# A change to a kernel

A Trainium2 kernel in raw Bass. Each change is traced through the code before it is run; then its result is given, and at the end why.

## The inputs

From the reference program:

~~~python
D_MODEL = 1024
BATCH = 1
SEQ = 256
DEPTH = 2
HY_WIDTH = 768
HY_EMB = 33
HY_FFN = 64
HY_FAST_DECAY_PCT = 0.3
HY_SLOW_DECAY_PCT = 1.5
HY_TARGET = 1e-2
HEAD_DIM = 64
ATT_GROUPS = ((128, 1), (512, 4), (2048, 16))
HEADS_PER_GROUP = 4
N_HEADS = HEADS_PER_GROUP * len(ATT_GROUPS)
ATT_WIDTH = N_HEADS * HEAD_DIM
ATT_OUT = HEADS_PER_GROUP * HEAD_DIM
ROPE_THETA = 10000.0
N_BRANCHES = 2
IN_SPLITS = (3 * HY_WIDTH, ATT_WIDTH, ATT_WIDTH, ATT_WIDTH, D_MODEL, D_MODEL)
IN_COLS = sum(IN_SPLITS)
N_EXPERTS = 16
N_GROUPS = 4
EXPERTS_PER_GROUP = N_EXPERTS // N_GROUPS
TOP_K = 2
D_EXPERT = 512
NORM_EPS = 1e-6
MASK_VALUE = -1e30
kernel_name = "hybrid_hyena_dilated_attn_grouped_moe_encoder"
_drawn_inputs = setup_inputs
def setup_inputs(seed: int = 0) -> dict:
    key = jax.random.key(seed)
    ks = iter(jax.random.split(key, 32))
    def nrm(shape, scale):
        return jax.random.normal(next(ks), shape, jnp.float32) * scale
    D, E, F = D_MODEL, N_EXPERTS, D_EXPERT
    C3 = 3 * HY_WIDTH
    return {
        "x": nrm((BATCH, SEQ, D), 1.0),
        "c": nrm((BATCH, D), 1.0),
        "norm1_g": 1.0 + nrm((DEPTH, D), 0.02),
        "norm2_g": 1.0 + nrm((DEPTH, D), 0.02),
        "w_ada": nrm((DEPTH, D, 6 * D), D ** -0.5),
        "b_ada": nrm((DEPTH, 6 * D), 0.02),
        "w_in": nrm((DEPTH, D, IN_COLS), D ** -0.5),
        "w_sc": nrm((DEPTH, 3, C3), 3 ** -0.5),
        "b_sc": nrm((DEPTH, C3), 0.02),
        "hf_w1": nrm((DEPTH, HY_EMB, HY_FFN), HY_EMB ** -0.5),
        "hf_b1": nrm((DEPTH, HY_FFN), 0.1),
        "hf_w2": nrm((DEPTH, HY_FFN, HY_FFN), HY_FFN ** -0.5),
        "hf_b2": nrm((DEPTH, HY_FFN), 0.1),
        "hf_w3": nrm((DEPTH, HY_FFN, HY_FFN), HY_FFN ** -0.5),
        "hf_b3": nrm((DEPTH, HY_FFN), 0.1),
        "hf_w4": nrm((DEPTH, HY_FFN, 2 * HY_WIDTH), 0.01),
        "hf_freq": 1.0 + nrm((DEPTH, HY_FFN), 0.01),
        "hy_bias": nrm((DEPTH, HY_WIDTH), 0.5),
        "w_br_h": nrm((DEPTH, HY_WIDTH, D), HY_WIDTH ** -0.5),
        "w_br_a": nrm((DEPTH, ATT_OUT, D), ATT_OUT ** -0.5),
        "w_out": nrm((DEPTH, D, D), D ** -0.5),
        "router_w": nrm((D, E), D ** -0.5),
        "router_bias": nrm((E,), 0.01),
        "moe_w1": nrm((DEPTH, E, D, F), D ** -0.5),
        "moe_w3": nrm((DEPTH, E, D, F), D ** -0.5),
        "moe_w2": nrm((DEPTH, E, F, D), F ** -0.5),
        "final_g": 1.0 + nrm((D,), 0.02),
    }
def setup_inputs(seed=0):
    import zlib
    import numpy as np
    out = dict(_drawn_inputs(seed))
    spreads = {}
    factors = {'hf_freq': 8.0, 'final_g': 2.796}
    for name, (base, spread) in spreads.items():
        noise = np.random.default_rng([zlib.crc32(name.encode()), seed]).standard_normal(out[name].shape)
        drawn = base * np.exp(spread * noise) if base else spread * noise
        out[name] = __import__('jax').numpy.asarray(drawn.astype(out[name].dtype))
    for name, factor in factors.items():
        out[name] = (out[name] * factor).astype(out[name].dtype)
    return out
~~~

## The kernel

This version passes the check below. Parts that the changes do not touch are left out, as marked.

~~~python
from contextlib import ExitStack
import numpy as np
import concourse.bass as bass
from concourse import mybir
F32 = mybir.dt.float32
I32 = mybir.dt.int32
ALU = mybir.AluOpType
ACT = mybir.ActivationFunctionType
AX = mybir.AxisListType
P = 128
D = 1024
SEQ = 256
DEPTH = 2
NT = SEQ // P
ND = D // P
HY = 768
NH_CH = HY // P
NSC = 3 * NH_CH
EMB = 33
FFN = 64
HD = 64
HALF = HD // 2
GROUPS = 3
# ... lines 24 to 33 left out
EPS = 1e-6
NEG = -1e30
CAP = 64
EXTRA = SEQ // CAP - 1
PAIRS = NE // 2
W = 512
HW2 = HY // 2
# ... lines 41 to 46 stand in the diff
N_BLOCKS = N_HEAD + BPP * PAIRS
RING = 6
PER_SLOT = N_BLOCKS // RING
assert N_BLOCKS % RING == 0 and N_HEAD % RING == 0
C_ID = 0
C_CT = C_ID + P
C_ST = C_CT + NT * SEQ
C_IC = C_ST + NT * SEQ
C_IS = C_IC + NT * SEQ
C_COS = C_IS + NT * SEQ
C_SIN = C_COS + SEQ
# ... lines 58 to 62 left out
C_ALL = C_DESC + NE
# ... lines 64 to 66 left out
R_BSC = R_WSC + 3 * NSC
R_HYB = R_BSC + NSC
# ... lines 69 to 77 left out
def constants():
    f64 = np.float64
    tab = np.zeros((P, C_ALL), f64)
    tab[:, C_ID:C_ID + P] = np.eye(P)
# ... lines 82 to 88 left out
    for t in range(NT):
        rows = slice(t * P, (t + 1) * P)
        tab[:, C_CT + t * SEQ:C_CT + (t + 1) * SEQ] = cos[rows]
        tab[:, C_ST + t * SEQ:C_ST + (t + 1) * SEQ] = sin[rows]
        tab[:, C_IC + t * SEQ:C_IC + (t + 1) * SEQ] = (cos * wt).T[rows] / (2 * SEQ)
        tab[:, C_IS + t * SEQ:C_IS + (t + 1) * SEQ] = (sin * wt).T[rows] / (2 * SEQ)
# ... lines 95 to 97 left out
    tab[:, C_COS:C_COS + SEQ] = np.tile(np.cos(ang), (P // HALF, 1))
    tab[:, C_SIN:C_SIN + SEQ] = -np.tile(np.sin(ang), (P // HALF, 1))
    tab[:, C_SIN + SEQ:C_SIN + 2 * SEQ] = np.tile(np.sin(ang), (P // HALF, 1))
    for t in range(NT):
        q = t * P + np.arange(P)
        tab[:, C_MASK + t * SEQ:C_MASK + (t + 1) * SEQ] = np.where(np.abs(q[:, None] - tok[None, :]) <= RADIUS, 0, NEG)
    for n, dil in enumerate(DILATION[1:]):
        q = np.arange(P)
        c = C_MASK + (NT + n) * SEQ
        tab[:, c:c + SEQ] = np.where((q[:, None] - tok[None, :]) % dil == 0, 0, NEG)
    tab[:, C_TRI:C_TRI + P] = np.triu(np.ones((P, P)), 1)
    tab[:, C_ONE:C_ONE + P] = 1.0
    tab[:, C_IOTA:C_IOTA + CAP] = np.arange(CAP)
    tab[:, C_DESC:C_DESC + NE] = NE - np.arange(NE)
    t = np.linspace(0.0, 1.0, SEQ, dtype=f32).astype(f64)
    deltas = np.linspace(np.log(1e-2) / 1.5, np.log(1e-2) / 0.3, HY, dtype=f32).astype(f64)
# ... lines 114 to 116 left out
    decay = np.stack([dec.reshape(NT, P, HY), dec_b.reshape(NT, P, HY)]).transpose(2, 0, 1, 3)
# ... lines 118 to 121 left out
    return (tab.astype(f32), np.ascontiguousarray(decay.astype(f32)), np.ascontiguousarray(zz.T.astype(f32)))
def trunk_kernel(nc, t, out):
    with ExitStack() as ctx:
# ... lines 125 to 131 left out
        xn = sb("xn", [P, NT, D])
        hT = sb("hT", [P, ND, SEQ])
        g1b = sb("g1b", [P, D])
        g2b = sb("g2b", [P, D])
        Kr = sb("Kr", [P, 2, HY])
        Ks = sb("Ks", [P, 2, HY])
        KX = sb("KX", [P, HY])
        x0T = sb("x0T", [P, NH_CH, SEQ])
        zvT = sb("zvT", [P, NH_CH, SEQ])
# ... lines 141 to 145 left out
        hrow = sb("hrow", [4, FFN])
        vT = sb("vT", [P, R_ALL])
        bT = sb("bT", [P, 6 * ND])
        hvT = sb("hvT", [FFN, 4])
        modT = sb("modT", [P, 6 * ND])
        A1 = sb("A1", [P, ND])
        A2 = sb("A2", [P, ND])
        hw1 = sb("hw1", [EMB, FFN])
        hw2 = sb("hw2", [FFN, FFN])
        hw3 = sb("hw3", [FFN, FFN])
        ss = sb("ss", [P, NT])
        rs = sb("rs", [P, NT])
        eps = sb("eps", [P, 1])
# ... lines 159 to 162 left out
        AREA = 6656
        area = sb("area", [P, AREA])
        cut = [0]
        def region(size):
            a = area[:, cut[0]:cut[0] + size]
            cut[0] += size
# ... lines 169 to 180 stand in the diff
        vv = region(NT * HY).rearrange("p (t n) -> p t n", t=NT)
        qm = xn[:, :, :].rearrange("p t d -> p (t d)").rearrange("p (x h n) -> p x h n", x=2, h=HPG)
        sm_0 = region(2 * SEQ).rearrange("p (t n) -> p t n", t=NT)
        tmp = region(2 * SEQ)
        sm = [sm_0, tmp.rearrange("p (t n) -> p t n", t=NT)]
        acc = area[:, cut[0]:cut[0] + 2 * W].rearrange("p (b n) -> p b n", b=2)
        pT = region(2 * SEQ).rearrange("p (t n) -> p t n", t=NT)
        yat = region(NT * GW).rearrange("p (t n) -> p t n", t=NT)
        cut[0] = 0
        ztok = region(NT * HY).rearrange("p (t c) -> p t c", t=NT)
        Yr = region(2 * HY).rearrange("p (m c) -> p m c", m=2)
        Ys = region(2 * HY).rearrange("p (m c) -> p m c", m=2)
        ct = [region(HW2) for _ in range(4)]
        cut[0] = 0
        merged = region(NT * D).rearrange("p (t d) -> p t d", t=NT)
        mT = xn[:, :, :].rearrange("p t d -> p (t d)").rearrange("p (k n) -> p k n", k=ND)
        sg = region(2 * NT * W).rearrange("p (b t n) -> p b t n", b=2, t=NT)
        mtmp = region(W)
        cut[0] = 0
        yacc = region(NT * D).rearrange("p (t d) -> p t d", t=NT)
        hg = hT[:, :, 0:P]
        hg_x = hT[:, :, P:2 * P]
        sel = region(NT * P).rearrange("p (t s) -> p t s", t=NT)
        selg = region(NT * P).rearrange("p (t s) -> p t s", t=NT)
        selT = region(SEQ)
        sil = region(FE)
        act = region(FE)
        actT = region(FE).rearrange("p (f s) -> p f s", f=NF)
        yS = region(D)
        posc = region(NT * 2).rearrange("p (t j) -> p t j", t=NT)
        gatec = region(NT * 2).rearrange("p (t j) -> p t j", t=NT)
        rt_at = cut[0]
        rt = [region(NT * NE) for _ in range(13)]
# ... lines 214 to 219 left out
        Krf = Kr[:, :, :].rearrange("p m c -> p (m c)")
# ... lines 221 to 224 left out
        sel_x = KX[:, 0:NT * P].rearrange("p (t s) -> p t s", t=NT)
        selg_x = KX[:, NT * P:2 * NT * P].rearrange("p (t s) -> p t s", t=NT)
# ... lines 227 to 229 left out
        bank = [ctx.enter_context(nc.psum_tensor(f"bank{i}", [P, 512], F32)) for i in range(8)]
        ident = cst[:, C_ID:C_ID + P]
        ctab = cst[:, C_CT:C_CT + NT * SEQ].rearrange("p (t f) -> p t f", t=NT)
        stab = cst[:, C_ST:C_ST + NT * SEQ].rearrange("p (t f) -> p t f", t=NT)
# ... lines 234 to 248 left out
        s_filter = sem("s_filter")
# ... lines 250 to 254 left out
        a_chain = sem("a_chain")
# ... lines 256 to 266 left out
        v_fu = sem("v_fu")
        a_fh = sem("a_fh")
        p_kt = sem("p_kt")
        v_kt = sem("v_kt")
        p_ks = sem("p_ks")
        a_ks = sem("a_ks")
        v_kx = sem("v_kx")
        a_sq = sem("a_sq")
        v_xn = sem("v_xn")
        p_tr = sem("p_tr")
        v_hT = sem("v_hT")
        p_u = sem("p_u")
        a_u = sem("a_u")
        v_u = sem("v_u")
# ... lines 281 to 316 left out
        v_layer = sem("v_layer")
# ... lines 318 to 322 left out
        def skip(eng, signals, at, times):
            for name, k in signals.items():
                at.wait_before(eng, name)
                eng.sem_inc(at.s[name], times * k)
        def first_credit(eng, signals):
            for sems in (main, ovf):
                for name in signals:
                    eng.sem_inc(sems[name], CREDIT)
# ... lines 331 to 345 left out
        stream = [("ada", b) for b in range(N_EARLY)]
        for c in range(NSC):
            if c % 4 == 3:
                stream.append(("in", c // 4))
            if c % 2 and c // 2 < N_ADA - N_EARLY:
                stream.append(("ada", N_EARLY + c // 2))
        stream += [("in", b) for b in range(NSC // 4, IN_A)]
# ... lines 353 to 358 stand in the diff
        block = ctx.enter_context(nc.Block())
        @block.sync
        def _(sp):
            sp.sem_inc(slots_free, RING)
            sp.wait_ge(s_start, 16 * N_START)
            sp.wait_ge(s_small, 16 * N_SMALL)
            with sp.Fori(0, DEPTH) as L:
                def load(n, dst, src):
                    sp.wait_ge(slots_free, L * N_BLOCKS + (n + 1))
                    sp.dma_start(dst, src).then_inc(slot_in[n % RING], 16)
                for n, (kind, b) in enumerate(stream):
                    if n == N_EARLY:
                        sp.wait_ge(s_filter, (L + 1) * 32)
                        sp.sem_inc(s_settled, 1)
# ... lines 373 to 378 left out
                    else:
                        src = {"ada": t["w_ada"], "in": t["w_in"], "out": t["w_out"]}[kind]
                        load(n, ring[n % RING][:, :].rearrange("p (k f) -> p k f", f=W),
                             src[L, :, b * W:(b + 1) * W].rearrange("(k p) f -> p k f", p=P))
# ... lines 383 to 391 left out
        def _(pool):
            with pool.Fori(0, DEPTH) as L:
# ... lines 394 to 410 left out
                for dst, src in loads:
                    pool.dma_start(dst, src).then_inc(s_small, 16)
                pool.wait_ge(v_layer, L + 1)
                settle(pool)
                pool.dma_start(decay, t["decay"]).then_inc(s_filter, 16)
                pool.dma_start(hw4, t["hf_w4"][L, :, :]).then_inc(s_filter, 16)
# ... lines 417 to 424 stand in the diff
                pool.wait_ge(p_br, (L + 1) * 8)
            pool.wait_ge(s_out, 16 * NT)
        @block.tensor
        def _(pe):
            def mm(dst, lhsT, rhs, start, stop):
                return pe.matmul(dst, lhsT, rhs, start=start, stop=stop, skip_group_check=True)
# ... lines 431 to 434 left out
            def free_after(done, value, n=1):
                pe.wait_ge(done, value)
                pe.sem_inc(slots_free, n)
            with pe.Fori(0, DEPTH) as L:
# ... lines 439 to 444 left out
                pe.wait_ge(v_layer, L + 1)
                pe.transpose(bank[6][:, 0:R_ALL], vrow[0:R_ALL, :], ident[0:R_ALL, 0:R_ALL])
                pe.transpose(bank[6][:, P:P + 6 * ND], brow[:, :], ident[0:6 * ND, 0:6 * ND])
                pe.transpose(bank[6][0:FFN, 2 * P:2 * P + 4], hrow[:, :], ident[0:4, 0:4]).then_inc(p_vec, 1)
                def ada_post(n):
                    pe.wait_ge(v_ada, L * N_ADA + n + 1)
                    if n // 2 in (2, 5):
# ... lines 452 to 454 left out
                        mm(bank[7][:, :], ones, acc[:, n % 2, :], True, True).then_inc(p_mod, 1)
                    else:
                        for j in range(4):
                            last = mm(bank[6][:, n * 4 + j:n * 4 + j + 1], acc[:, n % 2, j * P:(j + 1) * P],
                                      ones[:, 0:1], True, True)
                        last.then_inc(p_mod, 1)
                def ada(n):
# ... lines 462 to 464 left out
                    for h in range(2):
                        for j in range(4):
                            k = h * 4 + j
                            last = mm(bank[4 + n % 2][32 * j:32 * j + 32, :], cpad[:, k, :], w[:, k, :], h == 0, h == 1)
# ... lines 469 to 471 left out
                mm(bank[7][0:FFN, 0:SEQ], hw1[:, :], zpos[0:EMB, :], True, True).then_inc(p_fil, 1)
                ada(0)
                ada(1)
                for s, w in ((1, hw2), (2, hw3)):
                    pe.wait_ge(a_fh, L * 3 + s)
                    settle(pe)
                    mm(bank[7][0:FFN, 0:SEQ], w[:, :], fh[0:FFN, :], True, True).then_inc(p_fil, 1)
                    ada_post(2 * s - 2)
                    if s == 1:
                        ada(2)
                        ada_post(1)
# ... lines 483 to 516 stand in the diff
                        for tt in range(NT):
                            last = pe.transpose(bank[k // 2][:, (k % 2) * SEQ + tt * P:(k % 2) * SEQ + (tt + 1) * P],
# ... lines 519 to 546 stand in the diff
                    w = block_of("in", b)
                    if g >= 2:
                        pe.wait_ge(v_qk, L * 6 + g - 1)
                    for xx in range(2):
                        for k in range(ND):
                            for hh in range(HPG):
                                a = o + hh * HD + xx * HALF
                                last = mm(bank[4 + g % 2][hh * HALF:(hh + 1) * HALF, xx * SEQ:(xx + 1) * SEQ],
                                          w[:, k, a:a + HALF], hT[:, k, :], k == 0, k == ND - 1)
# ... lines 556 to 560 left out
                for tt in range(NT):
                    for half in range(2):
                        b, o, n = (7, GW, GW) if half == 0 else (8, 0, W)
                        w = block_of("in", b)
                        for k in range(ND):
                            last = mm(bank[6 + half][:, 0:n], hT[:, k, tt * P:(tt + 1) * P], w[:, k, o:o + n],
                                      k == 0, k == ND - 1)
                        last.then_inc(p_v, 1)
# ... lines 569 to 574 stand in the diff
                def scores(h):
                    g = h // HPG
                    pe.wait_ge(v_qm, L * GROUPS + g + 1)
                    if h >= 2:
                        pe.wait_ge(v_s, L * HEADS + h - 1)
                    for qt in range(NT):
                        for xx in range(2):
                            last = mm(bank[h % 2][:, qt * SEQ:(qt + 1) * SEQ], qm[:, xx, h % HPG, qt * P:(qt + 1) * P],
# ... lines 583 to 593 left out
                def values(h):
                    pe.wait_ge(a_pt, L * HEADS + h + 1)
                    for qt in range(NT):
                        for kt in range(NT):
                            last = mm(bank[4 + 2 * qt + h // 8][:, (h % 8) * HD:(h % 8 + 1) * HD],
# ... lines 599 to 615 left out
                for tt in range(NT):
                    for half in range(2):
                        for j in range(3):
                            c = half * 3 + j
                            last = pe.transpose(bank[1 + tt * 2 + half][:, j * P:(j + 1) * P],
                                                zvT[:, c, tt * P:(tt + 1) * P], ident)
# ... lines 622 to 624 left out
                for m in range(2):
                    for n in range(2):
# ... lines 627 to 630 left out
                        for s, tab in enumerate((ctab, stab)):
                            for tt in range(NT):
                                last = mm(bank[2 * (u % 2) + s][:, 0:HW2], tab[:, tt, m * P:(m + 1) * P],
                                          ztok[:, tt, n * HW2:(n + 1) * HW2], tt == 0, tt == NT - 1)
# ... lines 635 to 637 left out
                for c in range(NH_CH):
# ... lines 639 to 641 left out
                    for spec, tab in ((Yr, ictab), (Ys, istab)):
# ... lines 643 to 694 left out
                pe.wait_ge(v_hT, (L + 1) * 8)
# ... lines 696 to 705 left out
                mm(bank[5][:, 2 * NE:3 * NE], ones, rb[oh][:, 1, :], False, True).then_inc(p_pos, 1)
# ... lines 707 to 716 left out
                def up(at, buf, arrived, last_use):
                    at.wait(pe, "a_hg")
                    for which in range(2):
# ... lines 720 to 729 left out
                        if which == 0:
                            at.wait(pe, "p_up", 1)
                            settle(pe)
                            with pe.If(last_use):
                                pe.sem_inc(slots_free, 2)
# ... lines 735 to 762 left out
                with pe.Fori(0, PAIRS) as pr:
# ... lines 764 to 775 left out
                    with pe.If(n <= CAP):
                        pe.sem_inc(slots_free, 2)
# ... lines 778 to 785 left out
                    with pe.Else():
# ... lines 787 to 790 left out
                        with pe.Fori(0, EXTRA) as b:
                            ob = At(ovf, run * EXTRA + b)
                            with pe.If(n > b * CAP + CAP):
# ... lines 794 to 797 left out
                                with pe.If(n <= b * CAP + 2 * CAP):
                                    pe.sem_inc(slots_free, 2)
# ... lines 800 to 809 left out
                    pe.sem_inc(slots_free, 2)
# ... lines 811 to 813 left out
        def _(sc):
# ... lines 815 to 821 left out
            ]
            assert len(starts) == N_START
            for dst, src in starts:
                sc.dma_start(dst, src).then_inc(s_start, 16)
            first_credit(sc, ACT_SIGNALS)
            sc.wait_ge(p_c, 1)
# ... lines 828 to 836 stand in the diff
                                             accum_out=ss[:, tt:tt + 1])
# ... lines 838 to 862 stand in the diff
                        o, n = (0, GW) if half == 0 else (GW, W)
                        sc.activation(vv[:, tt, o:o + n], bank[6 + half][:, 0:n], ACT.Copy).then_inc(a_v, 1)
                for h in range(HEADS):
                    sc.wait_ge(v_s, L * HEADS + h + 1)
                    for qt in range(NT):
                        last = sc.activation(sm[h % 2][:, qt, :], sm[h % 2][:, qt, :], ACT.Exp,
# ... lines 869 to 874 left out
                    sc.activation(pT[:, :, :].rearrange("p t n -> p (t n)"), bank[2 + h % 2][:, :], ACT.Copy)\
# ... lines 876 to 879 left out
                sc.activation(yatT[:, :, :].rearrange("p c n -> p (c n)"), bank[0][:, :], ACT.Copy).then_inc(a_yat, 1)
                for tt in range(NT):
                    for half in range(2):
                        sc.wait_ge(p_zt, L * 4 + 2 * tt + half + 1)
                        sc.activation(ztok[:, tt, half * HW2:(half + 1) * HW2],
                                      bank[1 + tt * 2 + half][:, 0:HW2], ACT.Copy).then_inc(a_zt, 1)
# ... lines 886 to 891 left out
                for j in range(4):
                    sc.wait_ge(p_mt, L * 4 + j + 1)
                    sc.activation(mT[:, 2 * j:2 * j + 2, :].rearrange("p k n -> p (k n)"), bank[4 + j][:, :], ACT.Copy)\
# ... lines 895 to 899 left out
                def rows_to_h(at, buf):
                    at.wait(sc, "p_hg", 1)
                    for k in range(4):
                        last = sc.activation(buf[6][:, k, :], bank[2][:, k * P:(k + 1) * P], ACT.Identity,
                                             bias=modT[:, 3 * ND + k:3 * ND + k + 1], scale=A2[:, k:k + 1])
                    last.then_inc(at.s["a_hg"], 1)
                def middle(at, buf):
# ... lines 907 to 909 left out
                    sc.activation(buf[2], bank[4][:, 0:SEQ], ACT.Copy).then_inc(at.s["a_selT"], 1)
                    at.wait(sc, "p_actT")
                    sc.activation(actT[:, :, :].rearrange("p f s -> p (f s)"), bank[5][:, :], ACT.Copy)\
                      .then_inc(at.s["a_actT"], 1)
                    at.wait(sc, "p_down", 1)
                    sc.activation(buf[3][:, 0:W], bank[6][:, :], ACT.Copy).then_inc(at.s["a_yS"], 1)
# ... lines 916 to 936 left out
            sc.wait_ge(v_layer, DEPTH + 1)
            sc.dma_start(fing, t["final_g"].rearrange("(a n) -> a n", a=1).to_broadcast([P, D])).then_inc(s_fing, 16)
            sc.wait_ge(v_layer, DEPTH + 1)
            for tt in range(NT):
                last = sc.activation(xn[:, tt, :], x[:, tt, :], ACT.Square, scale=D ** -0.5,
# ... lines 942 to 944 left out
            sc.activation(rs[:, :], ss[:, :], ACT.Sqrt, bias=eps[:, :]).then_inc(a_sq, 1)
            for tt in range(NT):
                sc.wait_ge(v_fin, tt + 1)
                sc.dma_start(out[0, tt * P:(tt + 1) * P, :], xn[:, tt, :]).then_inc(s_out, 16)
            sc.wait_ge(s_out, 16 * NT)
# ... lines 950 to 957 stand in the diff
            dv.tensor_tensor(cpad[:, :, 0:1].rearrange("p k a -> p (k a)"), bank[0][:, 0:ND], stat[:, 0, 0:ND], ALU.mult)\
              .then_inc(v_c, 1)
            dv.wait_ge(s_start, 16 * N_START)
            count = [0]
            def rsqrt(link):
                link(dv.reciprocal(rs[:, :], rs[:, :]))
                link(dv.tensor_scalar(ss[:, :], ss[:, :], EPS, -0.5, ALU.add, ALU.mult))
                link(dv.tensor_tensor(ss[:, :], ss[:, :], rs[:, :], ALU.mult))
                link(dv.tensor_tensor(ss[:, :], ss[:, :], rs[:, :], ALU.mult))
                link(dv.scalar_tensor_tensor(rs[:, :], ss[:, :], 1.5, rs[:, :], ALU.add, ALU.mult))
            with dv.Fori(0, DEPTH) as L:
                def link(ins):
                    count[0] += 1
                    ins.then_inc(v_chain, 1)
                    dv.wait_ge(v_chain, L * N_CHAIN + count[0])
# ... lines 973 to 975 left out
                dv.tensor_copy(hvT[:, :], bank[6][0:FFN, 2 * P:2 * P + 4]).then_inc(v_vec, 1)
# ... lines 977 to 981 left out
                    dv.tensor_copy(acc[:, n % 2, :], bank[4 + n % 2][:, :]).then_inc(v_ada, 1)
                def ada_gate(n):
                    if n // 2 in (2, 5):
                        g = g1b if n // 2 == 2 else g2b
                        cols = slice((n % 2) * W, (n % 2 + 1) * W)
# ... lines 987 to 992 stand in the diff
                    if s >= 1:
                        dv.wait_ge(a_fh, L * 3 + s)
                    link(dv.tensor_scalar(u_, bank[7][0:FFN, 0:SEQ], hvT[:, s:s + 1], hvT[:, 3:4], ALU.add, ALU.mult))
                    link(dv.tensor_scalar(k_, u_, INV2PI, MAGIC, ALU.mult, ALU.add))
                    link(dv.tensor_scalar(k_, k_, MAGIC, None, ALU.subtract))
                    link(dv.scalar_tensor_tensor(u_, k_, -TWOPI_HI, u_, ALU.mult, ALU.add))
                    link(dv.scalar_tensor_tensor(u_, k_, -TWOPI_LO, u_, ALU.mult, ALU.add))
                    dv.tensor_scalar(u_, u_, PI_SAFE, -PI_SAFE, ALU.min, ALU.max).then_inc(v_fu, 1)
# ... lines 1001 to 1051 stand in the diff
                    last = dv.scalar_tensor_tensor(dst[:, 0:SEQ - 1], src[:, 1:SEQ], vT[:, w2c:w2c + 1],
                                                   dst[:, 0:SEQ - 1], ALU.mult, ALU.add)
                    if c >= 2 * NH_CH:
                        link(last)
                        z = zvT[:, c - 2 * NH_CH, :]
                        last = dv.tensor_tensor(z, z, dst, ALU.mult)
                    last.then_inc(v_u, 1)
                    if c % 2:
                        n = N_EARLY + c // 2
                        if n < N_ADA:
# ... lines 1062 to 1067 stand in the diff
                dv.scalar_tensor_tensor(A2[:, :], modT[:, 4 * ND:5 * ND], 1.0, vT[:, R_N2:R_N2 + ND],
                                        ALU.add, ALU.mult).then_inc(v_A2, 1)
                dv.wait_ge(v_A2, L + 1)
                dv.wait_ge(v_u, (L + 1) * NSC)
                for g in range(2 * GROUPS):
                    dv.wait_ge(p_qk, L * 6 + g + 1)
                    dst = (qr if g < GROUPS else kr)[:, g % GROUPS, :, :]
                    src = bank[4 + g % 2]
                    tv = tmp.rearrange("p (x n) -> p x n", x=2)
                    for xx in range(2):
                        dv.tensor_tensor(dst[:, xx, :], src[:, xx * SEQ:(xx + 1) * SEQ], rcos, ALU.mult)
                    for xx in range(2):
                        last = dv.tensor_tensor(tv[:, xx, :], src[:, (1 - xx) * SEQ:(2 - xx) * SEQ],
                                                rsin[:, xx * SEQ:(xx + 1) * SEQ], ALU.mult)
                    link(last)
                    dv.tensor_tensor(dst, dst, tv, ALU.add).then_inc(v_qk, 1)
                    dv.wait_ge(v_qk, L * 6 + g + 1)
                dv.wait_ge(g_qm, L + 1)
                for h in range(HEADS):
                    g = h // HPG
                    if h % HPG == 0:
                        if h:
                            dv.wait_ge(p_s, L * HEADS + h)
                        for hh in range(HPG):
                            rows = slice(hh * HALF, (hh + 1) * HALF)
# ... lines 1093 to 1098 left out
                    for qt in range(NT):
                        last = dv.tensor_tensor_reduce(out=sm[h % 2][:, qt, :], in0=bank[h % 2][:, qt * SEQ:(qt + 1) * SEQ],
                                                       in1=mask(g, qt), scale=1.0, scalar=-3e38, op0=ALU.add, op1=ALU.max,
# ... lines 1102 to 1115 left out
                for g in range(GROUPS):
                    last = dv.tensor_tensor(d_[:, g, :], m_[:, g, :], M_, ALU.subtract)
# ... lines 1118 to 1123 left out
                link(dv.tensor_tensor(M_, w_[:, 0, :], w_[:, 1, :], ALU.add))
                link(dv.tensor_tensor(M_, M_, w_[:, 2, :], ALU.add))
# ... lines 1126 to 1130 left out
                for qt in range(NT):
                    for g in range(GROUPS):
                        for hh in range(HPG):
                            h = g * HPG + hh
                            o = bank[4 + 2 * qt + h // 8][:, (h % 8) * HD:(h % 8 + 1) * HD]
                            dst = yat[:, qt, hh * HD:(hh + 1) * HD]
                            wq = w_[:, g, hh * NT + qt:hh * NT + qt + 1]
                            if g == 0:
                                last = dv.tensor_scalar(dst, o, wq, None, ALU.mult)
                            else:
                                last = dv.scalar_tensor_tensor(dst, o, wq, dst, ALU.mult, ALU.add)
# ... lines 1142 to 1147 stand in the diff
                        dv.wait_ge(p_z, L * 4 + u + 1)
                        if u:
                            dv.wait_ge(v_z, L * 4 + u)
                        cols = slice(n * HW2, (n + 1) * HW2)
                        zr, zs = bank[2 * (u % 2)][:, 0:HW2], bank[2 * (u % 2) + 1][:, 0:HW2]
                        kx = KX[:, cols] if m == 0 else Kr[:, 1, cols]
                        dv.tensor_tensor(ct[0], zr, Kr[:, m, cols], ALU.mult)
                        dv.tensor_tensor(ct[1], zs, Ks[:, m, cols], ALU.mult)
                        dv.tensor_tensor(ct[2], zr, Ks[:, m, cols], ALU.mult)
                        link(dv.tensor_tensor(ct[3], zs, kx, ALU.mult))
                        dv.tensor_tensor(Yr[:, m, cols], ct[0], ct[1], ALU.subtract)
                        dv.tensor_tensor(Ys[:, m, cols], ct[2], ct[3], ALU.add).then_inc(v_z, 1)
                        u += 1
                for c in range(NH_CH):
                    dv.wait_ge(p_y, L * NH_CH + c + 1)
                    link(dv.scalar_tensor_tensor(zvT[:, c, :], zvT[:, c, :], vT[:, R_HYB + c:R_HYB + c + 1],
                                                 bank[4 + c % 4][:, 0:SEQ], ALU.mult, ALU.add))
                    dv.tensor_tensor(x0T[:, c, :], x0T[:, c, :], zvT[:, c, :], ALU.mult).then_inc(v_y, 1)
                for q in range(4):
                    for tt in range(NT):
                        dv.wait_ge(a_gate, L * 8 + 2 * q + tt + 1)
                        dv.wait_ge(p_br, L * 8 + 2 * q + tt + 1)
                        cols = slice((q % 2) * W, (q % 2 + 1) * W)
                        if q < 2:
                            dv.tensor_tensor(merged[:, tt, cols], bank[2 + tt][:, :], sg[:, q % 2, tt, :], ALU.mult)\
                              .then_inc(v_br, 1)
                        else:
                            link(dv.tensor_tensor(mtmp, bank[2 + tt][:, :], sg[:, q % 2, tt, :], ALU.mult))
                            dv.tensor_tensor(merged[:, tt, cols], merged[:, tt, cols], mtmp, ALU.add).then_inc(v_br, 1)
                            dv.wait_ge(v_br, L * 8 + 2 * q + tt + 1)
                for n in range(2):
                    for tt in range(NT):
                        dv.wait_ge(p_wo, L * 4 + 2 * n + tt + 1)
                        cols = slice(n * W, (n + 1) * W)
                        link(dv.tensor_tensor(mtmp, bank[2 * n + tt][:, :], g1b[:, cols], ALU.mult))
                        link_last = dv.tensor_tensor(x[:, tt, cols], x[:, tt, cols], mtmp, ALU.add)
                        link_last.then_inc(v_wo, 1)
                        dv.wait_ge(v_wo, L * 4 + 2 * n + tt + 1)
                norm(1, L * 2 + 2).then_inc(v_xn, 1)
                to_h(1, A2, 3 * ND)
                link(dv.memset(yacc, 0.0))
                dv.wait_ge(a_lg, L + 1)
                for tt in range(NT):
                    last = dv.tensor_tensor(rb[biased][:, tt, :], rb[score][:, tt, :], rbias[:, :], ALU.add)
                link(last)
                b4, p4, q4 = g4[biased], g4[pair], g4[tA]
                for tt in range(NT):
                    dv.tensor_tensor(p4[:, tt, :, 0:3], b4[:, tt, :, 0:3], b4[:, tt, :, 1:4], ALU.add)
                    dv.tensor_tensor(p4[:, tt, :, 3:4], b4[:, tt, :, 0:1], b4[:, tt, :, 3:4], ALU.add)
                    last = dv.tensor_tensor(q4[:, tt, :, 0:2], b4[:, tt, :, 0:2], b4[:, tt, :, 2:4], ALU.add)
# ... lines 1198 to 1203 left out
                def first_max(dst, src, width, mx, key):
                    link(dv.tensor_reduce(mx, src, AX.X, ALU.max))
                    for tt in range(NT):
                        last = dv.scalar_tensor_tensor(key[:, tt, :], src[:, tt, :], mx[:, tt:tt + 1],
# ... lines 1208 to 1210 left out
                    for tt in range(NT):
                        last = dv.tensor_scalar(dst[:, tt, :], key[:, tt, :], mx[:, tt:tt + 1], None, ALU.is_equal)
# ... lines 1213 to 1227 left out
                dv.tensor_tensor(rt[oh], rt[oh1], rt[oh2], ALU.add).then_inc(v_oh, 1)
# ... lines 1229 to 1243 left out
                def select(at, buf, col):
# ... lines 1245 to 1249 left out
                    for tt in range(NT):
                        for j in range(2):
                            cols = slice(j * CAP, (j + 1) * CAP)
# ... lines 1253 to 1269 left out
                def accumulate(at):
                    k = 0
                    for tt in (1, 0):
                        for n in range(2):
                            k += 1
                            cols = slice(n * W, (n + 1) * W)
# ... lines 1276 to 1283 left out
                with dv.Fori(0, PAIRS) as pr:
# ... lines 1285 to 1294 left out
                    with dv.If(n > CAP):
                        dv.tensor_scalar(rt[pos_], rt[pos_], float(CAP), None, ALU.subtract).then_inc(v_ovf, 1)
# ... lines 1297 to 1302 left out
                    with dv.If(n <= CAP):
                        skip(dv, DVE_SIGNALS, At(ovf, run * EXTRA), EXTRA)
                        dv.sem_inc(v_ovf, EXTRA + 1)
                    with dv.Else():
                        with dv.Fori(0, EXTRA) as b:
                            ob = At(ovf, run * EXTRA + b)
                            with dv.If(b > 0):
                                dv.tensor_scalar(rt[pos_], rt[pos_], float(CAP), None, ALU.subtract).then_inc(v_ovf, 1)
# ... lines 1311 to 1321 left out
                        dv.tensor_scalar(rt[pos_], rt[pos_], float(CAP * EXTRA), None, ALU.add).then_inc(v_ovf, 1)
# ... lines 1323 to 1328 left out
                last.then_inc(v_layer, 1)
                assert count[0] == N_CHAIN, count[0]
            L = DEPTH
            dv.wait_ge(a_sq, 2 * DEPTH + 1)
# ... lines 1333 to 1360 left out
~~~

## The check

Each version is built for the chip and then run in the instruction-level simulator with its race detector on. The run must end, and the outputs must be finite and agree with the reference within bounds. A version can fail by a data race, a semaphore race, a deadlock, NaN or inf, wrong values, a read of memory that it has not written, or a refusal by the build. The simulator fills memory that was never written with NaN and refuses most reads of bytes that still belong to an earlier tile. The race detector takes semaphore waits and drains, with what follows from them, as order. Queue order serves between TensorE's matmuls and transposes, except in the row-tile case below; on another engine it does not order a compute instruction's write after an earlier compute instruction's read, whatever the distance. It also counts as data races, when nothing orders them, two engines on one PSUM bank and 32-partition quadrant, reads included; two matmuls from different row tiles of one tiling mode into one bank and quadrant; and two Pool instructions in which different Q7 cores both read or both write the same 16 partitions, the cores being counted from each operand's start partition. A wait on an engine's compute instruction covers its earlier compute instructions. Most reads of SBUF or PSUM bytes last written under another tensor's name are refused, padding included.

## Change 1, to the kernel above

~~~diff
--- before.py
+++ after.py
@@ -41,6 +41,8 @@
 SCALE = HD ** -0.5
 N_ADA = 6 * D // W
 IN_A = 9
+C_SPEC = 5
+C_NYQ = C_SPEC + 4
 N_EARLY = 4
 N_HEAD = N_ADA + IN_A + 7 + 2
 BPP = 6
@@ -169,12 +171,11 @@
             assert cut[0] <= AREA, cut[0]
             return a
         decay = region(2 * NT * HY).rearrange("p (b t c) -> p b t c", b=2, t=NT)
-        kfb = [a[:, :, :].rearrange("p k n -> p (k n)").rearrange("p (t c) -> p t c", t=NT) for a in (x0T, zvT)]
         fu = region(SEQ)
         fk = region(SEQ)
         fh = region(SEQ)
         zpos = yatT[:, 0, :]
-        hw4 = xn[:, :, :].rearrange("p t d -> p (t d)")[0:FFN, 0:2 * HY]
+        hw4 = region(2 * HY)[0:FFN, :]
         cut[0] = 0
         qr = region(GROUPS * 2 * SEQ).rearrange("p (g x n) -> p g x n", g=GROUPS, x=2)
         kr = region(GROUPS * 2 * SEQ).rearrange("p (g x n) -> p g x n", g=GROUPS, x=2)
@@ -353,6 +354,10 @@
         stream += [("in", 9), ("brh", 0), ("in", 10), ("brh", 1), ("in", 11), ("in", 12), ("bra", 0), ("out", 0), ("out", 1)]
         assert len(stream) == N_HEAD
         at_ = {key: n for n, key in enumerate(stream)}
+        def taps_after(c):
+            return range(2 * c, 2 * c + 2) if c < 4 else ()
+        def spectra_after(c):
+            return range(2 * (c - C_SPEC), 2 * (c - C_SPEC) + 2) if C_SPEC <= c < C_SPEC + 4 else ()
         s_settled = sem("s_settled")
         def settle(eng):
             eng.sem_inc(s_settled, 1)
@@ -417,8 +422,6 @@
                 for n, g in ((2, g1b), (5, g2b)):
                     pool.dma_start(g[:, :], t["b_ada"][L, n * D:(n + 1) * D].rearrange("(a n) -> a n", a=1)
                                    .to_broadcast([P, D])).then_inc(s_gbias, 16)
-                pool.wait_ge(a_ks, (L + 1) * 8)
-                pool.wait_ge(v_kx, (L + 1) * 2)
                 pool.wait_ge(p_tr, L * 8 + 4)
                 settle(pool)
                 pool.memset(qm, 0.0).then_inc(g_qm, 1)
@@ -483,34 +486,6 @@
                         ada(3)
                     else:
                         ada_post(3)
-                pe.wait_ge(a_fh, (L + 1) * 3)
-                pe.wait_ge(s_filter, (L + 1) * 32)
-                u = 0
-                for b in range(2):
-                    for lt in range(NT):
-                        for n in range(2):
-                            if u >= 4:
-                                pe.wait_ge(v_kt, L * 10 + u - 3)
-                            mm(bank[u % 4][:, 0:HW2], fh[0:FFN, lt * P:(lt + 1) * P],
-                               hw4[:, b * HY + n * HW2:b * HY + (n + 1) * HW2], True, True).then_inc(p_kt, 1)
-                            u += 1
-                pe.wait_ge(v_kt, (L + 1) * 10)
-                u = 0
-                for b, tab in ((0, ctab), (1, stab)):
-                    for m in range(2):
-                        for n in range(2):
-                            if u >= 4:
-                                pe.wait_ge(a_ks, L * 8 + u - 3)
-                            for lt in range(NT):
-                                last = mm(bank[u % 4][:, 0:HW2], tab[:, lt, m * P:(m + 1) * P],
-                                          decay[:, b, lt, n * HW2:(n + 1) * HW2], lt == 0, lt == NT - 1)
-                            last.then_inc(p_ks, 1)
-                            u += 1
-                for n in range(2):
-                    for lt in range(NT):
-                        last = mm(bank[4 + n][0:1, 0:HW2], stab[:, lt, 0:1],
-                                  decay[:, 0, lt, n * HW2:(n + 1) * HW2], lt == 0, lt == NT - 1)
-                last.then_inc(p_ks, 1)
                 def transposes_to_h(q):
                     pe.wait_ge(v_xn, L * 2 + q + 1)
                     for k in range(ND):
@@ -519,28 +494,57 @@
                                                 xn[:, tt, k * P:(k + 1) * P], ident)
                         if k % 2:
                             last.then_inc(p_tr, 1)
-                pe.wait_ge(a_ks, (L + 1) * 8)
                 transposes_to_h(0)
+                def taps(u):
+                    if u == 0:
+                        pe.wait_ge(a_fh, (L + 1) * 3)
+                        pe.wait_ge(s_filter, (L + 1) * 32)
+                    b, lt, n = u // (2 * NT), u // 2 % NT, u % 2
+                    if u >= 2:
+                        pe.wait_ge(v_kt, L * 10 + u - 1)
+                    mm(bank[2 + n][:, 0:HW2], fh[0:FFN, lt * P:(lt + 1) * P],
+                       hw4[:, b * HY + n * HW2:b * HY + (n + 1) * HW2], True, True).then_inc(p_kt, 1)
+                def spectrum(u):
+                    b, m, n = u // 4, u // 2 % 2, u % 2
+                    if u < 2:
+                        pe.wait_ge(v_kt, (L + 1) * 10)
+                    else:
+                        pe.wait_ge(a_ks, L * 8 + u - 1)
+                    for lt in range(NT):
+                        last = mm(bank[2 + n][:, 0:HW2], (ctab, stab)[b][:, lt, m * P:(m + 1) * P],
+                                  decay[:, b, lt, n * HW2:(n + 1) * HW2], lt == 0, lt == NT - 1)
+                    last.then_inc(p_ks, 1)
+                def nyquist():
+                    pe.wait_ge(a_ks, (L + 1) * 8)
+                    for n in range(2):
+                        for lt in range(NT):
+                            last = mm(bank[2 + n][0:1, 0:HW2], stab[:, lt, 0:1],
+                                      decay[:, 0, lt, n * HW2:(n + 1) * HW2], lt == 0, lt == NT - 1)
+                    last.then_inc(p_ks, 1)
                 for c in range(NSC):
                     w = block_of("in", c // 4)
-                    if c >= 4:
-                        pe.wait_ge(v_u, L * NSC + c - 3)
+                    if c >= 2:
+                        pe.wait_ge(v_u, L * NSC + c - 1)
                     for k in range(ND):
                         if c == 0 and k % 2 == 0:
                             pe.wait_ge(v_hT, L * 8 + k // 2 + 1)
-                        last = mm(bank[c % 4][:, 0:SEQ], w[:, k, (c % 4) * P:(c % 4 + 1) * P], hT[:, k, :],
+                        last = mm(bank[c % 2][:, 0:SEQ], w[:, k, (c % 4) * P:(c % 4 + 1) * P], hT[:, k, :],
                                   k == 0, k == ND - 1)
                     last.then_inc(p_u, 1)
                     if c % 4 == 3:
                         free_after(p_u, L * NSC + c + 1)
                     if c % 2:
                         n = N_EARLY + c // 2
-                        if n == N_EARLY:
-                            pe.wait_ge(v_kx, (L + 1) * 2)
                         if n < N_ADA:
                             ada(n)
                         if N_EARLY < n <= N_ADA:
                             ada_post(n - 1)
+                    for u in taps_after(c):
+                        taps(u)
+                    for u in spectra_after(c):
+                        spectrum(u)
+                    if c == C_NYQ:
+                        nyquist()
                 for g in range(2 * GROUPS):
                     col = NSC * P + g * GW
                     b, o = col // W, col % W
@@ -569,6 +573,7 @@
                     if tt == 0:
                         pe.wait_ge(a_v, L * 4 + 2)
                 free_after(p_v, L * 4 + 4, 2)
+                pe.wait_ge(v_kx, (L + 1) * 2)
                 pe.wait_ge(v_u, (L + 1) * NSC)
                 pe.wait_ge(v_qk, (L + 1) * 6)
                 pe.wait_ge(a_v, (L + 1) * 4)
@@ -828,9 +833,6 @@
             sc.activation(stat[:, 0, 0:ND], bank[0][:, 0:ND], ACT.Sigmoid).then_inc(a_c, 1)
             sc.wait_ge(s_start, 16 * N_START)
             with sc.Fori(0, DEPTH) as L:
-                for s in range(3):
-                    sc.wait_ge(v_fu, L * 3 + s + 1)
-                    sc.activation(fh[0:FFN, :], fu[0:FFN, :], ACT.Sin).then_inc(a_fh, 1)
                 def squares(q):
                     for tt in range(NT):
                         last = sc.activation(xn[:, tt, :], x[:, tt, :], ACT.Square, scale=D ** -0.5,
@@ -838,25 +840,24 @@
                     last.then_inc(a_chain, 1)
                     sc.wait_ge(a_chain, L * 2 + q + 1)
                     sc.activation(rs[:, :], ss[:, :], ACT.Sqrt, bias=eps[:, :]).then_inc(a_sq, 1)
-                sc.wait_ge(p_kt, (L + 1) * 8)
                 sc.wait_ge(v_layer, L + 1)
                 squares(0)
-                u = 0
-                for dst in (Kr, Ks):
-                    for m in range(2):
-                        for n in range(2):
-                            sc.wait_ge(p_ks, L * 9 + u + 1)
-                            sc.activation(dst[:, m, n * HW2:(n + 1) * HW2], bank[u % 4][:, 0:HW2], ACT.Copy)\
-                              .then_inc(a_ks, 1)
-                            u += 1
+                for s in range(3):
+                    sc.wait_ge(v_fu, L * 3 + s + 1)
+                    sc.activation(fh[0:FFN, :], fu[0:FFN, :], ACT.Sin).then_inc(a_fh, 1)
                 for c in range(NSC):
                     sc.wait_ge(p_u, L * NSC + c + 1)
                     if c >= 2 * NH_CH + 1:
                         sc.wait_ge(v_u, L * NSC + c)
                     dst = x0T[:, c, :] if c < NH_CH else zvT[:, c - NH_CH, :] if c < 2 * NH_CH else tmp[:, 0:SEQ]
-                    sc.activation(dst, bank[c % 4][:, 0:SEQ], ACT.Identity,
+                    sc.activation(dst, bank[c % 2][:, 0:SEQ], ACT.Identity,
                                   bias=vT[:, R_BSC + c:R_BSC + c + 1],
                                   scale=vT[:, R_WSC + NSC + c:R_WSC + NSC + c + 1]).then_inc(a_u, 1)
+                    for u in spectra_after(c):
+                        b, m, n = u // 4, u // 2 % 2, u % 2
+                        sc.wait_ge(p_ks, L * 9 + u + 1)
+                        sc.activation((Kr, Ks)[b][:, m, n * HW2:(n + 1) * HW2], bank[2 + n][:, 0:HW2], ACT.Copy)\
+                          .then_inc(a_ks, 1)
                 for tt in range(NT):
                     for half in range(2):
                         sc.wait_ge(p_v, L * 4 + 2 * tt + half + 1)
@@ -950,8 +951,7 @@
         @block.vector
         def _(dv):
             first_credit(dv, DVE_SIGNALS)
-            dv.sem_inc(v_layer, 1)
-            dv.memset(eps[:, :], EPS)
+            dv.memset(eps[:, :], EPS).then_inc(v_layer, 1)
             dv.memset(cpad[:, :, :], 0.0).then_inc(v_c, 1)
             dv.wait_ge(a_c, 1)
             dv.wait_ge(v_c, 1)
@@ -987,6 +987,19 @@
                         dv.wait_ge(s_gbias, (L + 1) * 32)
                         dv.wait_ge(p_mod, L * N_ADA + n + 1)
                         dv.tensor_tensor(g[:, cols], bank[7][:, :], g[:, cols], ALU.add).then_inc(v_mod, 1)
+                def norm(q, nsq):
+                    dv.wait_ge(a_sq, nsq)
+                    rsqrt(link)
+                    for tt in range(NT):
+                        last = dv.tensor_scalar(xn[:, tt, :], x[:, tt, :], rs[:, tt:tt + 1], None, ALU.mult)
+                    return last
+                def to_h(q, A, shift):
+                    for j in range(4):
+                        dv.wait_ge(p_tr, L * 8 + 4 * q + j + 1)
+                        for k in (2 * j, 2 * j + 1):
+                            last = dv.tensor_scalar(hT[:, k, :], bank[j][:, (k % 2) * SEQ:(k % 2 + 1) * SEQ],
+                                                    A[:, k:k + 1], modT[:, shift + k:shift + k + 1], ALU.mult, ALU.add)
+                        last.then_inc(v_hT, 1)
                 u_, k_ = fu[0:FFN, :], fk[0:FFN, :]
                 for s in range(3):
                     dv.wait_ge(p_fil, L * 3 + s + 1)
@@ -1001,51 +1014,40 @@
                     if s < 2:
                         ada_copy(2 * s)
                         ada_copy(2 * s + 1)
+                    if s == 0:
+                        norm(0, L * 2 + 1).then_inc(v_xn, 1)
                 dv.wait_ge(p_mod, L * N_ADA + N_EARLY)
                 cols = slice(0, 2 * ND)
                 link(dv.tensor_tensor(modT[:, cols], bank[6][:, cols], bT[:, cols], ALU.add))
                 dv.scalar_tensor_tensor(A1[:, :], modT[:, ND:2 * ND], 1.0, vT[:, R_N1:R_N1 + ND], ALU.add, ALU.mult)\
                   .then_inc(v_A1, 1)
                 dv.wait_ge(v_A1, L + 1)
-                dv.wait_ge(s_filter, (L + 1) * 32)
-                u = 0
-                for b in range(2):
-                    for lt in range(NT):
-                        for n in range(2):
-                            dv.wait_ge(p_kt, L * 8 + u + 1)
-                            cols = slice(n * HW2, (n + 1) * HW2)
-                            dv.tensor_tensor(kfb[b][:, lt, cols], bank[u % 4][:, 0:HW2], decay[:, b, lt, cols], ALU.mult)\
-                              .then_inc(v_kt, 1)
-                            u += 1
-                dv.wait_ge(v_kt, L * 10 + 8)
-                dv.tensor_tensor(decay[:, 0, :, :], kfb[0], kfb[1], ALU.add).then_inc(v_kt, 1)
-                dv.tensor_tensor(decay[:, 1, :, :], kfb[0], kfb[1], ALU.subtract).then_inc(v_kt, 1)
-                def norm(q, nsq):
-                    dv.wait_ge(a_sq, nsq)
-                    rsqrt(link)
-                    for tt in range(NT):
-                        last = dv.tensor_scalar(xn[:, tt, :], x[:, tt, :], rs[:, tt:tt + 1], None, ALU.mult)
-                    return last
-                def to_h(q, A, shift):
-                    for j in range(4):
-                        dv.wait_ge(p_tr, L * 8 + 4 * q + j + 1)
-                        for k in (2 * j, 2 * j + 1):
-                            last = dv.tensor_scalar(hT[:, k, :], bank[j][:, (k % 2) * SEQ:(k % 2 + 1) * SEQ],
-                                                    A[:, k:k + 1], modT[:, shift + k:shift + k + 1], ALU.mult, ALU.add)
-                        last.then_inc(v_hT, 1)
-                norm(0, L * 2 + 1).then_inc(v_xn, 1)
-                dv.wait_ge(a_ks, (L + 1) * 8)
-                dv.wait_ge(p_ks, (L + 1) * 9)
-                link(dv.tensor_copy(KX[:, :], Kr[:, 0, :]))
-                for n in range(2):
-                    last = dv.tensor_copy(KX[0:1, n * HW2:(n + 1) * HW2], bank[4 + n][0:1, 0:HW2])
-                last.then_inc(v_kx, 1)
-                dv.memset(Ks[0:1, 0, :], 0.0).then_inc(v_kx, 1)
                 to_h(0, A1, 0)
+                def decayed(u):
+                    b, lt, n = u // (2 * NT), u // 2 % NT, u % 2
+                    if u == 0:
+                        dv.wait_ge(s_filter, (L + 1) * 32)
+                    dv.wait_ge(p_kt, L * 8 + u + 1)
+                    part = decay[:, b, lt, n * HW2:(n + 1) * HW2]
+                    dv.tensor_tensor(part, bank[2 + n][:, 0:HW2], part, ALU.mult).then_inc(v_kt, 1)
+                def directions():
+                    dv.wait_ge(v_kt, L * 10 + 8)
+                    dv.tensor_tensor(decay[:, 0, :, :], decay[:, 0, :, :], decay[:, 1, :, :], ALU.add).then_inc(v_kt, 1)
+                    dv.wait_ge(v_kt, L * 10 + 9)
+                    dv.scalar_tensor_tensor(decay[:, 1, :, :], decay[:, 1, :, :], -2.0, decay[:, 0, :, :],
+                                            ALU.mult, ALU.add).then_inc(v_kt, 1)
+                def nyquist_row():
+                    dv.wait_ge(a_ks, (L + 1) * 8)
+                    dv.wait_ge(p_ks, (L + 1) * 9)
+                    link(dv.tensor_copy(KX[:, :], Kr[:, 0, :]))
+                    for n in range(2):
+                        last = dv.tensor_copy(KX[0:1, n * HW2:(n + 1) * HW2], bank[2 + n][0:1, 0:HW2])
+                    last.then_inc(v_kx, 1)
+                    dv.memset(Ks[0:1, 0, :], 0.0).then_inc(v_kx, 1)
                 for c in range(NSC):
                     dv.wait_ge(a_u, L * NSC + c + 1)
                     dst = x0T[:, c, :] if c < NH_CH else zvT[:, c - NH_CH, :] if c < 2 * NH_CH else tmp[:, 0:SEQ]
-                    src = bank[c % 4]
+                    src = bank[c % 2]
                     link(dv.scalar_tensor_tensor(dst[:, 1:SEQ], src[:, 0:SEQ - 1], vT[:, R_WSC + c:R_WSC + c + 1],
                                                  dst[:, 1:SEQ], ALU.mult, ALU.add))
                     w2c = R_WSC + 2 * NSC + c
@@ -1062,6 +1064,12 @@
                             ada_copy(n)
                         if N_EARLY < n <= N_ADA:
                             ada_gate(n - 1)
+                    for u in taps_after(c):
+                        decayed(u)
+                    if c == 3:
+                        directions()
+                    if c == C_NYQ:
+                        nyquist_row()
                 dv.wait_ge(p_mod, (L + 1) * N_ADA)
                 cols = slice(3 * ND, 5 * ND)
                 link(dv.tensor_tensor(modT[:, cols], bank[6][:, cols], bT[:, cols], ALU.add))
@@ -1142,6 +1150,7 @@
                         if g < GROUPS - 1:
                             link(last)
                 last.then_inc(v_yat, 1)
+                dv.wait_ge(v_kx, (L + 1) * 2)
                 u = 0
                 for m in range(2):
                     for n in range(2):
~~~

### Trace

1. The diff, in order.
 - `C_SPEC = 5`, `C_NYQ = 9`, with `taps_after` (c 0..3) and `spectra_after` (c 5..8).
 - `kfb` (over `x0T`, `zvT`) goes. `hw4` moves from `xn` to a region of `area`.
 - Pool loses its waits on `a_ks` and `v_kx` before `memset(qm)`.
 - PE: taps, spectra and Nyquist move into the c loop on banks 2 and 3. Projections use `bank[c % 2]` with `v_u` distance 2. The `v_kx` wait moves to after the V matmuls.
 - ACT: `squares(0)` comes first, without the `p_kt` wait. `a_ks` copies sit inside the c loop.
 - DVE: `v_layer` rides on the `eps` memset, `norm(0)` runs at s == 0, decay is in place, `nyquist_row` is at c == 9, and a `v_kx` wait precedes the spectrum product.

2. Space. decay is 2·2·768 = 3072, so fu is 3072..3328, fk 3328..3584, fh 3584..3840, hw4 3840..5376. The limit is 6656. The attention layout has qr and kr in 0..3072, vv 3072..4608, sm_0 4608..5120, tmp 5120..5632, acc 5632..6656. Does early `acc` touch hw4? No: hw4 ends at 5376.

3. Who overwrites hw4 while taps need it? `tmp[:, 0:SEQ]` (5120..5376) is written by ACT from c = 12, after `p_u` of c = 12. Taps are issued by c = 3 and a wait on an engine's compute instruction covers its earlier compute instructions. vv follows `p_v`, sm follows scores. qr and kr land on decay after `p_qk`, behind Nyquist's reads at c = 9. DVE's own reads of decay in `directions` are ordered too: they end in `v_kt`, PE waits `(L + 1) * 10`, and DVE later waits on ACT's `a_u`, which follows `p_u`. Closed.

4. Who used hw4's bytes before the load? In the MoE layout yacc to act run 0..3840, actT is 3840..4352, yS 4352..5376. Pool loads after `pool.wait_ge(v_layer, L + 1)`, and DVE's last accumulation consumes PE's reads of yS and actT. The accumulate body is left out, but its order is what decay's load already rests on for the lower bytes. All are bytes of `area`, so the name agrees.

5. xn without the old waits. `squares(0)` writes xn after `v_layer` L+1, when the previous layer's uses are finished. `norm` waits `a_sq` ≥ L*2+1 and ACT's Sqrt waits `a_chain`. PE transposes wait `v_xn`. Pool's memset waits `p_tr` ≥ L*8+4, all four transpose pairs. hw4 no longer lives there, so the dropped `a_ks` and `p_kt` waits have nothing in xn left to guard. At L = 0, is `eps` ordered before ACT's Sqrt? `dv.memset(eps[:, :], EPS).then_inc(v_layer, 1)` answers it.

6. Start-up order. DVE at s = 0: `p_fil` 1, `v_fu` 1, copies 0 and 1, then norm. ACT: squares need only `v_layer` and start loads, then `v_fu` 1, so `a_fh` 1. PE: ada 0 and 1 are issued before it waits `a_fh` 1. DVE at s = 1 then finds `p_fil` 2 and `a_fh` 1. No cycle. `norm` and `to_h` are defined above their use; the links are still five in `rsqrt` and one for KX, and the removed block had none beyond these, so the `N_CHAIN` assertion count stays.

7. Banks at the turn to projections. Transposes write banks 0..3; `to_h` reads `bank[j]`. PE's c = 0 waits `v_hT` L*8+1 to L*8+4 across k, so bank 0 is free at k = 0, and banks 1..3 before c = 1 and `taps(0)`. For c = 2 the wait is `v_u` ≥ L*18+1: c = 0 is finished on DVE, and DVE had waited `a_u`, so ACT's read of bank 0 is over as well. For c = 17, `v_u` ≥ 16 releases bank 1 from c = 15. Closed.

8. Taps by hand. u = 0 goes to bank 2, u = 1 to bank 3. u = 2 waits `v_kt` ≥ L*10+1, which is `decayed(0)`. u = 7 waits 6, `decayed(5)`, the previous user of bank 3. DVE matches with `p_kt` L*8+u+1. Does DVE get stuck at c = 1 in `ada_copy(4)`? PE issues `ada(4)` before `taps(2)`, and `taps(2)` needs only `decayed(0)` from after c = 0. At c = 3 the order is ada(5), ada_post(4), taps 6 and 7 against copy 5, gate 4, decayed 6 and 7. It runs through.

9. In-place decay. `decayed` multiplies PSUM into the same elements of decay after `s_filter`; one PSUM input, legal for VectorE. `directions` waits 8, writes a+b, waits 9, writes −2b+(a+b) = a−b. This equals the old pair apart from fp32 rounding. `v_kt` gains 8+2 = 10 per layer, as PE expects.

10. Spectra. u = 0, 1 wait `v_kt` 10(L+1), so every tap read of banks 2 and 3 is finished. u = 2 waits `a_ks` ≥ L*8+1; u = 7 waits 6, the copy of u = 5. ACT copies u = 0, 1 after its c = 5 and u = 6, 7 after c = 8, so PE at c = 6 finds its credit without depending on c = 7. Destinations: b = 0 Kr, b = 1 Ks, with ctab and stab as before.

11. Nyquist. PE waits `a_ks` 8, writes row 0 of banks 2 and 3, and brings `p_ks` to 9. DVE at c = 9 first does copy 8, whose `ada(8)` PE issued earlier, then waits `a_ks` 8 and `p_ks` 9. KX is copied, linked, then its row 0 replaced; Ks row 0 is cleared after ACT's copies. ACT goes on to c = 10 unblocked.
 The next use of banks 2 and 3 is the attention transposes, whose ACT reader uses `bank[2 + h % 2]`. PE's new `v_kx` ≥ 2(L+1) stands before scores; V uses 6 and 7, qk 4 and 5. DVE reads Ks and KX after its own `v_kx` wait.

12. Removed `v_kx` wait at n == N_EARLY. It kept ada(4) off banks 4 and 5 while Nyquist was read there. Nyquist has left those banks; DVE's earlier ada copies were awaited in `ada_post(2)` and `ada_post(3)` through `v_ada`. Bank 7: `ada_post(4)` at c = 3 overwrites the filter's bank after `taps(0)` waited `a_fh` 3, which follows DVE's reads.

13. x0T and zvT are now first written by ACT at c = 0 and c = 6, after `v_layer`; Kr and KX, MoE buffers at times, are likewise written after it. Row tiles: taps contract over 64 rows and spectra over 128, but `v_kt` separates them in banks 2 and 3.

14. Weighing: no fault was found in counts, banks or buffers. The riskiest new access is `taps(u)` reading hw4 in `area` and writing banks 2 and 3 inside the projection loop; it is closed by `pe.wait_ge(s_filter, (L + 1) * 32)` with `pe.wait_ge(v_kt, L * 10 + u - 1)`. The forecast is a pass, with residual doubt in left-out lines.

Verdict before the run: it passes the check (chance of passing: 85 in 100).

### Result

The version passed the check.

## Why change 1 passed

A near version failed with a data race:

~~~text
RaceCondition: Single-core race (core 0)
READ(eps) without proper synchronization with prior op WRITE(eps) which is DVE instruction #1, but this READ is only synchronized with DVE instructions through #0.
Prior Instruction I-2934 : DVE Memset out=[dt.float32@eps_set:[[1, 128], [1, 1]]] mode=Const constant=897988541 
Current Instruction I-2456 : ACT Activation wait:S[a_chain]>=R[Activation_tmp_2453] out=[dt.float32@rs_set:[[2, 128], [1, 2]]] in=[dt.float32@ss_set:[[2, 128], [1, 2]], dt.float32@eps_set:[[1, 128], [1, 1]], 1, 0] func=ActivationFunctionType.Sqrt  update:S[a_sq]++1
~~~

From that version to this one:

~~~diff
--- before.py
+++ after.py
@@ -952,6 +952,5 @@
         def _(dv):
             first_credit(dv, DVE_SIGNALS)
-            dv.sem_inc(v_layer, 1)
-            dv.memset(eps[:, :], EPS)
+            dv.memset(eps[:, :], EPS).then_inc(v_layer, 1)
             dv.memset(cpad[:, :, :], 0.0).then_inc(v_c, 1)
             dv.wait_ge(a_c, 1)
~~~

The weakest place is ACT's first read of `eps`. Before the change, `squares(0)` came after three `sc.wait_ge(v_fu, ...)` waits and `sc.wait_ge(p_kt, (L + 1) * 8)`. The `v_fu` increments sit on DVE instructions later than the memset, so they covered it. The change moves the Sin loop behind `squares(0)` and drops the `p_kt` wait. In layer 0, `sc.wait_ge(v_layer, L + 1)` is then the wait that has to cover DVE's memset; `a_chain` is ACT's own.

The near version kept `dv.sem_inc(v_layer, 1)` ahead of `dv.memset(eps[:, :], EPS)`. Its message names the pair: the WRITE of `eps`, DVE instruction #1 (I-2934), and the Sqrt activation (I-2456), "only synchronized with DVE instructions through #0". A value of 1 in `v_layer` said nothing about the memset.

`dv.memset(eps[:, :], EPS).then_inc(v_layer, 1)` puts the increment on the write itself. The deciding rule comes from the message and the check's text: a wait on a compute instruction's increment covers that instruction and the compute instructions before it on its engine, not later ones. The Trainium skill's PSUM page states the related rule that an increment attached to an engine instruction fires on its completion.

The simulator pass settles nothing about the chip; a chip run is not run.

The trace in hindsight. The forecast was right. Step 5 decided it: it asked whether `eps` is ordered before ACT's Sqrt at L = 0 and quoted the memset that carries the `v_layer` increment. It did not spell out that the old `v_fu` and `p_kt` waits had given that order. Step 14 named the taps as the riskiest access; the near version's run points to `eps` instead.



Step 4 rested on the left-out accumulate body, and step 11 on the left-out attention transposes into banks 2 and 3. The wait that step 12 uses is printed: `pe.wait_ge(v_ada, L * N_ADA + n + 1)` in `ada_post`. The pass settles these doubts for the simulator's check.

To carry over. When a change moves a reader ahead of waits on another engine, check each constant it reads, such as `eps`, for a remaining wait whose increment sits on the write or on a later compute instruction of the writing engine, not on a `sem_inc` ahead of it.
